# A change to a kernel

A Trainium2 kernel in raw Bass. Each change is traced through the code before it is run; then its result is given, and at the end why.

## The inputs

From the reference program:

~~~python
D_MODEL = 1024
BATCH = 1
SEQ = 256
DEPTH = 2
MIX_WIDTH = 2 * D_MODEL
HEAD_DIM = 128
HGRN_WIDTH = MIX_WIDTH // 2
NSA_WIDTH = MIX_WIDTH - HGRN_WIDTH
HGRN_HEADS = HGRN_WIDTH // HEAD_DIM
NSA_HEADS = NSA_WIDTH // HEAD_DIM
NSA_KV_GROUPS = 2
NSA_HEADS_PER_GROUP = NSA_HEADS // NSA_KV_GROUPS
KV_WIDTH = NSA_KV_GROUPS * HEAD_DIM
N_BRANCHES = 3
HGRN_CHUNK = 64
CMP_BLOCK = 32
CMP_STRIDE = 16
SEL_BLOCK = 64
N_SELECT = 16
WINDOW = 512
Q_BLOCK = 128
ROPE_THETA = 500000.0
ROT_DIM = HEAD_DIM // 4
NORM_EPS = 1e-6
FORCE_SCORE = 1e4
IN_SPLITS = (HGRN_WIDTH, HGRN_WIDTH, HGRN_WIDTH, HGRN_WIDTH,
             NSA_WIDTH, KV_WIDTH, KV_WIDTH, KV_WIDTH, KV_WIDTH, KV_WIDTH, KV_WIDTH,
             NSA_HEADS * N_BRANCHES, NSA_WIDTH)
IN_COLS = sum(IN_SPLITS)
CHUNK = 64
N_MEM = 256
EPS = 1e-6
NEG_INF = -1e30
RET_THETA = 10000.0
RET_HEADS = 4
RET_DK = 64
RET_DV = 128
MLA_HEADS = 8
MLA_Q_RANK = 256
MLA_KV_RANK = 128
MLA_NOPE = 64
MLA_ROPE = 32
MLA_DV = 64
def setup_inputs(seed=0):
    out = dict(first_inputs(seed))
    for name, value in second_inputs(seed + 1).items():
        if name != "x":
            out[name + "_2"] = value
    return out
def setup_inputs(seed=0):
    import zlib
    import numpy as np
    out = dict(_drawn_inputs(seed))
    spreads = {}
    factors = {'cmp_pos_k': 8.0,
     'cmp_b1_k': 8.0,
     'cmp_b1_v': 8.0,
     'mla_q_norm_2': 8.0,
     'mla_kv_norm_2': 5.565,
     'diff_lambda_2': 4.69}
    for name, (base, spread) in spreads.items():
        noise = np.random.default_rng([zlib.crc32(name.encode()), seed]).standard_normal(out[name].shape)
        drawn = base * np.exp(spread * noise) if base else spread * noise
        out[name] = __import__('jax').numpy.asarray(drawn.astype(out[name].dtype))
    for name, factor in factors.items():
        out[name] = (out[name] * factor).astype(out[name].dtype)
    return out
~~~

## The kernel

This version passes the check below. Parts that the changes do not touch are left out, as marked.

~~~python
import math
from contextlib import ExitStack
import numpy as np
import concourse.bass as bass
from concourse import mybir
F32 = mybir.dt.float32
F32R = mybir.dt.float32r
I32 = mybir.dt.int32
ALU = mybir.AluOpType
ACT = mybir.ActivationFunctionType
AX = mybir.AxisListType.X
P = 128
# ... lines 13 to 34 left out
    at = 0
# ... lines 36 to 49 left out
    end = np.arange(15) * 16 + 31
# ... lines 51 to 75 left out
CONSTS, COLS, FIXED = const_table()
# ... lines 77 to 81 left out
    def mark(self, sem, *names, by=1):
        self.count[sem.name] = self.count.get(sem.name, 0) + by
        for name in names:
            self.place[name] = (sem, self.count[sem.name])
        return sem, by
    def at(self, name):
        return self.place[name] if self.final else (None, 1)
    def last(self, sem):
        return sem, self.count[sem.name]
# ... lines 91 to 93 left out
    def wait_ge(self, sem, value):
        if sem is not None and self.seen.get(sem.name, 0) < value:
            self.seen[sem.name] = value
            self.eng.wait_ge(sem, value)
class Mute:
    def then_inc(self, sem, by):
        return self
    def wait_ge(self, sem, value):
        return self
# ... lines 103 to 109 left out
        self.prod = sem("s_prod")
        self.turned = sem("s_turned")
        self.attn = sem("s_attn")
# ... lines 113 to 120 left out
        self.vout = sem("s_vout")
        self.vstat = sem("s_vstat")
        self.vstep = sem("s_vstep")
# ... lines 124 to 136 left out
        self.i, self.ap, self.r, self.after = i, ap, r, after
# ... lines 138 to 140 left out
    def take(self):
        return Slot(*self.bufs.pop(0))
    def give(self, slot, *events):
        self.bufs.append((slot.i, slot.ap, slot.r, events))
class Piece:
    def __init__(self, i, src, k, n, cut):
        self.i, self.slot, self.src, self.k, self.n, self.cut = i, i % NRAW, src, k, n, cut
# ... lines 148 to 151 left out
        self.pairs, self.hi, self.lo = pairs, {}, {}
# ... lines 153 to 161 left out
def h3(ap, n):
    return ap.rearrange("p (h d) -> p h d", h=n)
def bc(ap, n):
    return ap.unsqueeze(2).to_broadcast([ap.shape[0], ap.shape[1], n])
# ... lines 166 to 173 left out
G_PRE, G_LB, G_F1, G_MIX, G_F2, G_CR, G_ON, G_BK, G_BV, G_QN, G_KN, G_PK, G_PV = (
    0, 16, 32, 64, 96, 128, 176, 178, 180, 182, 186, 192, 256)
TAB, TAB_LN = "exp_and_others", "natural_log_exp_and_others"
class Memory:
    def __init__(self, nc, ctx):
        def sb(name, shape, dt=F32):
            return ctx.enter_context(nc.sbuf_tensor(name, shape, dt))
# ... lines 181 to 188 left out
        self.swap = sb("swap", [P, 1024])
        self.gpost = sb("gpost", [P, 1024])
# ... lines 191 to 196 stand in the diff
        o, n = COLS[name]
# ... lines 198 to 204 stand in the diff
        if more == "align":
# ... lines 206 to 211 stand in the diff
        while live and plan.work < goal:
            step = next(side, "end")
            live = step != "end"
            if step == "rest":
                break
        yield
    yield from side
# ... lines 219 to 230 stand in the diff
        self.steps, self.work = [], 0
        self.U = Shelf([(m.units[:, i, :], m.units_r[:, i, :]) for i in range(NUNIT)])
        self.B = Shelf([(b[:, :], None) for b in m.banks])
        self.at = 0
        self.used, self.made, self.cuts = [], [], []
        self.n_split = self.n_ended = 0
        self.hold = True
        self.flip = 0
        self.n = 0
    def do(self, kind, **how):
        self.steps.append((kind, how))
# ... lines 242 to 265 left out
    def split_next(self, need=False):
# ... lines 267 to 284 left out
    def piece(self, src, k, n, cut=True):
# ... lines 286 to 292 left out
    def weight(self, w, r0, k, c0, n):
        per = min(k, PIECE // n)
        parts = []
        for k0 in range(0, k, per):
            some = min(per, k - k0)
            parts.append((k0, self.piece(rows(w, r0 + 128 * k0, some, c0, n), some, n)))
        return parts
# ... lines 300 to 303 left out
    def pairs(self, n):
        return Rows([(self.U.take(), self.U.take()) for _ in range(n)])
    def give_pairs(self, h, *events):
        for hi, lo in h.pairs:
            self.U.give(hi, *events)
            self.U.give(lo, *events)
# ... lines 310 to 316 left out
    def mm_tok(self, name, w, h, banks, k0=0, first=True, last=True):
        for pi, (kk0, p) in enumerate(w):
            for t in range(2):
                self.tok(name, p, t, banks[t], h, k0 + kk0, first and pi == 0, last and pi == len(w) - 1)
                yield 0
# ... lines 322 to 326 left out
        for pi, (k0, p) in enumerate(w):
# ... lines 328 to 342 left out
    def turn(self, name, src, need, dst, t, gains=None, scal=None, h=None):
# ... lines 344 to 357 left out
    def copy(self, name, need, dst, src, eng=None, after=()):
        self.do("copy", name=name, need=need, dst=dst, src=src, eng=eng or self.other(), after=after)
        return ("copied", name)
    def silu(self, name, need, dst, src, after=()):
        self.do("silu", name=name, need=need, dst=dst, src=src, after=after)
        return ("silu", name)
    def rope(self, name, need, src, dst, nh, hd, o, hf, tab, after=(), ready=()):
# ... lines 365 to 369 left out
    def scores(self, name, need, nh, L, of, steps, bias, scale):
        per = 512 // max(L, 128)
        u = self.U.take()
        p3 = u.ap[:, 0:nh * L].rearrange("p (h l) -> p h l", h=nh)
# ... lines 374 to 380 left out
        mx, sm = self.st(nh), self.st(nh)
        self.do("soft", name=name, nh=nh, p3=p3, mx=mx, sm=sm, scored=("scored", name, q))
        return u, p3, sm, ("soft", name)
    def turned(self, name, u, p3, nh, nkey, need, rows_=P):
        res = []
        for j in range(nkey):
            bank, w, eng = self.B.take(), self.U.take(), self.other()
            self.work += nh * rows_
            self.do("keys", name=name, j=j, nh=nh, p3=p3, need=need, rows_=rows_, bank=bank, dst=w, eng=eng)
            self.B.give(bank, ("keyed", name, j))
# ... lines 391 to 400 stand in the diff
    def head_rms(self, name, need, bank, nh, d, half=False):
        tmp = self.U.take()
        ss = self.st(nh)
# ... lines 404 to 408 left out
        ss = self.st(1)
# ... lines 410 to 412 left out
        tmp, made = row
        self.turn(name, tmp.ap, [made], None, t, gains=gains, h=h)
        self.U.give(tmp, ("turnp", name, 1))
class Seam:
    def __init__(self, plan, name, gain_order, yb=None, gsrc=None, half=False, norm=True):
        self.plan, self.name, self.yb, self.half, self.norm = plan, name, yb, half, norm
# ... lines 419 to 428 left out
    def turn(self, t):
        plan, name = self.plan, f"{self.name}.x{t}"
# ... lines 431 to 441 left out
            self.row[t] = plan.norm_a(f"{self.name}.n{t}", plan.xt[t].ap, [plan.x_made[t]])
# ... lines 443 to 451 stand in the diff
                    seam.turn_row0()
                if t:
# ... lines 454 to 461 stand in the diff
        seam.turn_row0()
    seam.turn(1)
# ... lines 464 to 466 left out
def make_plan(A, m, order):
    plan = Plan(A, m, order)
    U, B, do, st = plan.U, plan.B, plan.do, plan.st
    cst, gT = m.cst, m.gT
# ... lines 471 to 473 left out
    plan.xt = [U.take(), U.take()]
    plan.x_made = [("x_in",), ("x_in",)]
    plan.gp_used = None
# ... lines 477 to 484 left out
    bank = B.take()
# ... lines 486 to 500 left out
    def tables():
# ... lines 502 to 526 left out
        for tab, o, hf in (("ret", 0, 32), ("mla", 32, 16), ("dif", 48, 8)):
            for t in range(2):
# ... lines 529 to 534 stand in the diff
        def jobs():
            return [(f"{N}.kv{br}", plan.weight(w_in, 0, 8, c0, 512), [B.take(), B.take()])
                    for br, c0 in enumerate((5632, 6144))]
        made = []
        h = yield from begin(plan, seam, lambda: made.extend(jobs()) or made)
        early = [j[2] for j in made]
        def proj_tok(name, c0, n):
            banks = [[B.take()], [B.take()]]
            yield from plan.mm_tok(name, plan.weight(w_in, 0, 8, c0, n), h, banks)
            return [(banks[t][0], ("prod", name, t)) for t in range(2)]
        def proj_ch(name, c0, n):
# ... lines 546 to 551 stand in the diff
        for br in range(2):
            for t in range(2):
# ... lines 554 to 559 left out
                B.give(b, r)
# ... lines 561 to 571 stand in the diff
            for br in range(2):
                b = B.take()
                plan.work += 512
                do("k_turn", name=(N, br), ksrc=ksrc.ap, br=br, need=k_made, bank=b)
                c = plan.copy(f"{N}.kT{br}", [("k_turn", N, br)], kT.ap[:, br * 512:br * 512 + 512], b.ap,
                              after=kT.after)
# ... lines 578 to 585 stand in the diff
                rt = []
                for t, (b, pr) in enumerate((yield from proj_tok(f"{N}.q{g}", 4096 + 512 * g, 512))):
# ... lines 588 to 592 left out
                qrows.append((qs, rt))
# ... lines 594 to 610 stand in the diff
                posg = (G_PK if which == 0 else G_PV) + 32 * l
# ... lines 612 to 618 stand in the diff
                                   False)
# ... lines 620 to 642 left out
                if which == 0:
# ... lines 644 to 649 left out
                    plan.work += 30
# ... lines 651 to 666 stand in the diff
            plan.work += 3 * 8 * 256 + 512
# ... lines 668 to 671 left out
            do("gate_turn", name=N, src=u.ap, bank=b2, dst=both_gates)
            U.give(u, ("gate_turn", N))
# ... lines 674 to 694 stand in the diff
                    if br == 0:
                        krhs, k_need, bias = kcs[:, g * 16:g * 16 + 15], kc_made, cst(f"cmp{t}")
# ... lines 697 to 699 left out
                    q3 = h3(qT[g].ap, 4)
                    def of(hh, j, krhs=krhs, q3=q3, t=t):
# ... lines 702 to 744 stand in the diff
            tl, tc = U.take(), U.take()
# ... lines 746 to 772 left out
            yield from both(gate_f(), query())
            st_["qf", hg] = (q_, k_, bb, key[0], made_q[-1], ("key", H), ("log_key", H))
# ... lines 775 to 781 stand in the diff
                b = B.take()
# ... lines 783 to 787 left out
            def level(lev):
                R = U.take()
# ... lines 790 to 796 stand in the diff
                if li + depth < 8:
# ... lines 798 to 800 left out
                if lev == 128:
# ... lines 802 to 804 left out
                    a01x = plan.copy(f"{H}.a01", [("pairs", H, lev, 0)], a01.ap[:, 0:512], b.ap, "act", a01.after)
                    B.give(b, a01x)
                    U.give(R, ("pairs", H, lev, 0))
                else:
# ... lines 809 to 813 left out
                    old = lev
                    U.give(R, ("pairs", H, lev, 1))
# ... lines 816 to 868 stand in the diff
        N = f"{which}{l}"
        made = []
# ... lines 871 to 908 left out
        yb = [[B.take(), B.take()], [B.take(), B.take()]]
# ... lines 910 to 919 left out
        nxt = Seam(plan, f"{N}.y", gain_order, yb, A[f"{which}_norms_2"][l, 1:2, :], half=True, norm=norm)
        end = Rows(quads[4].pairs + quads[5].pairs)
# ... lines 922 to 927 left out
    def mixing(l, seam, mk):
        w_in = A["w_in_2"][l]
        N = f"m{l}"
        first_cols = ((1536, 416), (0, 512))
        made = []
# ... lines 933 to 945 left out
        def mla_in():
# ... lines 947 to 949 left out
            for t, (b, pr) in enumerate((yield from proj(1536, 416))):
                tmp = U.take()
                ss = st(2)
                M = f"{N}.l{t}"
# ... lines 954 to 970 left out
            for t in range(2):
# ... lines 972 to 974 left out
                for g in range(2):
                    M = f"{N}.qb{t}{g}"
# ... lines 977 to 1001 left out
            for what, src, dst in (("q", qs, qT), ("k", ks, kT)):
                for t in range(2):
                    for g in range(2):
                        b = B.take()
                        M = f"{N}.{what}T{t}{g}"
# ... lines 1007 to 1015 left out
        def mla():
# ... lines 1017 to 1020 left out
            def group(g):
                for t in range(2):
                    L = P * (t + 1)
                    M = f"{N}.a{g}{t}"
                    def of(i, j, t=t, L=L):
                        return (h3(qT[g].ap[0:96, :], 4)[:, i, t * P:t * P + P], h3(kT[g].ap[0:96, :], 4)[:, i, 0:L])
# ... lines 1027 to 1044 left out
        def diff():
# ... lines 1046 to 1077 left out
            def tile(t):
# ... lines 1079 to 1081 left out
                    def of(i, j, jj=jj):
                        return (h3(qT.ap[64 * jj:64 * jj + 64, :], 4)[:, i, t * P:t * P + P],
                                h3(kT.ap[64 * jj:64 * jj + 64, :], 4)[:, i, 0:L])
# ... lines 1085 to 1088 left out
                D = f"{N}.dd{t}"
# ... lines 1090 to 1162 left out
        g_made = [[], [], []]
# ... lines 1164 to 1192 left out
        acc = [U.take(), U.take()]
# ... lines 1194 to 1223 left out
        sT = plan.pairs(2)
# ... lines 1225 to 1228 left out
    def out_proj(name, wd, sT, turn, gsrc):
        yb = [[B.take(), B.take()], [B.take(), B.take()]]
        nxt = Seam(plan, name, gain_order, yb, gsrc)
# ... lines 1232 to 1239 stand in the diff
        N = f"k{l}"
        mm_ = [U.take(), U.take()]
# ... lines 1242 to 1250 left out
        kT, vv, k_made, v_made = kv
# ... lines 1252 to 1274 left out
        N = f"x{l}"
        seam.turn(1)
        kT, vv, k_made, v_made = kv
# ... lines 1278 to 1280 left out
        for _ in range(4):
# ... lines 1282 to 1291 left out
        qT = [U.take(), U.take()]
        q_made = [[], []]
# ... lines 1294 to 1309 left out
            def of(i, j, t=t):
                k = 2 * i + j
                return quad(qT[k // 4].ap)[:, k % 4, t * P:t * P + P], quad(kT[k // 4].ap)[:, k % 4, :]
# ... lines 1313 to 1315 left out
        for u_ in (*qT, *kT):
# ... lines 1317 to 1345 left out
    seam = Seam(plan, "in", gain_order)
    seam.turn(0)
    for l in range(2):
        seam = drive(first_layer(l, seam))
    do("load_swap", which=1, used=[("decay", "a1.h1")])
    for l in range(2):
        seam = drive(ffn(l, seam, "ffn1"))
        kv = ([], [], [], [])
        mk = mem_kv(l, kv)
        seam = drive(mixing(l, seam, mk))
        seam = drive(cross(l, seam, mk, kv))
        seam = drive(ffn(l, seam, "ffn2", norm=l == 0))
# ... lines 1358 to 1360 left out
def tensor_program(pe, m, s, ev, steps):
    hold, at, mark = Held(pe), ev.at, ev.mark
# ... lines 1363 to 1414 left out
    def turn(name, q, src, need, bank, **_):
        for n in (*need, *bank.after):
            hold.wait_ge(*at(n))
        for i in range(4):
            k = 4 * q + i
            turned = pe.transpose(bank.ap[:, i * P:i * P + P], src[:, k * P:k * P + P], ident)
        turned.then_inc(*mark(s.turned, ("turnp", name, q)))
    def scores(name, need, q, n, L, of, steps, bank, **_):
        for e in (*need, *bank.after):
            hold.wait_ge(*at(e))
        for i in range(n):
            for j in range(steps):
                left, right = of(q + i, j)
                score = pe.matmul(bank.ap[:, i * L:i * L + L], left, right, start=j == 0, stop=j == steps - 1,
                                  skip_group_check=True)
        score.then_inc(*mark(s.attn, ("scores", name, q)))
    def keys(name, j, nh, p3, need, rows_, bank, **_):
        for n in (*need, *bank.after):
            hold.wait_ge(*at(n))
# ... lines 1434 to 1447 stand in the diff
            hold.wait_ge(*at(n))
        for t in range(2):
            for g in range(2):
                i = (2 * br + t) * 256 + g * P
                turned = pe.transpose(bank.ap[:, g * 256 + t * P:g * 256 + t * P + P], ksrc[:, i:i + P], ident)
        turned.then_inc(*mark(s.turned, ("k_turn", *name)))
    def cmp_1(name, p, half, e4, bank, **_):
# ... lines 1455 to 1462 left out
        product.then_inc(*mark(s.prod, ("wdone", p.i), *([("cmp_1", name)] if half else [])))
# ... lines 1464 to 1509 left out
    def same(name, t, need, k_, q_, bank, **_):
# ... lines 1511 to 1515 left out
        score.then_inc(*mark(s.attn, ("pairs", name, 0, t)))
    def across(name, R, bank, **_):
# ... lines 1518 to 1522 left out
        for i in range(4):
            score = pe.matmul(bank.ap[:, i * P:i * P + P], r3[:, i, 0:P], r3[:, i, P:256], start=True, stop=True,
                              skip_group_check=True)
        score.then_inc(*mark(s.attn, ("pairs", name, 128, 0)))
    def within(name, lev, t, R, bank, **_):
# ... lines 1528 to 1532 left out
        for i in range(4):
# ... lines 1534 to 1544 stand in the diff
            product = pe.matmul(bank.ap[:, i * P:i * P + P], AT[:, i * P:i * P + P], vh[t][:, c0:c0 + P], start=t == 0,
                                stop=True, skip_group_check=True)
        product.then_inc(*mark(s.attn, ("hgrn_v", name, t)))
    def latent_turn(name, src, bank, **_):
# ... lines 1549 to 1551 left out
        for i in range(3):
            turned = pe.transpose(bank.ap[:, i * P:i * P + P], src[:, i * P:i * P + P], ident)
        turned.then_inc(*mark(s.turned, ("latent_turn", name)))
    def mla_q(name, p, need, qaT, t, g, bank, **_):
# ... lines 1556 to 1562 left out
        product.then_inc(*mark(s.prod, ("mla_q", name), *([("wdone", p.i)] if t and g else [])))
# ... lines 1564 to 1617 left out
    hold, at, mark, last = Held(act), ev.at, ev.mark, ev.last
# ... lines 1619 to 1624 left out
    def turn(name, q, bank, dst, t, scal, eng, **_):
        if eng == "act":
            hold.wait_ge(*at(("turnp", name, q)))
            for n in dst.after:
                hold.wait_ge(*at(n))
            if scal is not None:
                hold.wait_ge(*at(("gT",)))
            act.activation(seen(dst.ap, t), quad(bank.ap), ACT.Copy, scale=1.0 if scal is None else scal).then_inc(
                *mark(s.acopy, ("turned", name, q)))
# ... lines 1634 to 1639 left out
    def copy(name, need, dst, src, eng, after, **_):
        if eng == "act":
            for n in (*need, *after):
                hold.wait_ge(*at(n))
            act.activation(dst, src, ACT.Copy).then_inc(*mark(s.acopy, ("copied", name)))
    def silu(name, need, dst, src, after, **_):
        for n in (*need, *after):
            hold.wait_ge(*at(n))
        act.activation(dst, src, ACT.Tanh, bias=0.0, scale=0.5).then_inc(*mark(s.gate, ("tanh", name)))
    def gates(name, need, dst, src, after=(), **_):
# ... lines 1650 to 1652 left out
        act.activation(dst, src, ACT.Tanh, bias=0.0, scale=0.5).then_inc(*mark(s.gate, ("gates", *name)))
# ... lines 1654 to 1769 left out
def vector_program(dve, m, s, ev, steps):
    hold, at, mark, last = Held(dve), ev.at, ev.mark, ev.last
    gT = m.gT
# ... lines 1773 to 1776 left out
        dve.tensor_copy(gT[:, 192:320], bank.ap[:, 192:320]).then_inc(*mark(s.vout, ("gT",)))
# ... lines 1778 to 1781 left out
    def turn(name, q, bank, dst, t, gains, eng, **_):
        if eng == "dve":
            hold.wait_ge(*at(("turnp", name, q)))
            for n in dst.after:
                hold.wait_ge(*at(n))
            if gains is not None:
                hold.wait_ge(*at(("gT",)))
                dve.tensor_tensor(seen(dst.ap, t), quad(bank.ap), bc(gains[:, 4 * q:4 * q + 4], P), ALU.mult).then_inc(
                    *mark(s.vout, ("turned", name, q)))
            else:
                dve.tensor_copy(seen(dst.ap, t), quad(bank.ap)).then_inc(*mark(s.vout, ("turned", name, q)))
# ... lines 1793 to 1797 left out
    def copy(name, need, dst, src, eng, after, **_):
        if eng == "dve":
            for n in (*need, *after):
                hold.wait_ge(*at(n))
            dve.tensor_copy(dst, src).then_inc(*mark(s.vout, ("copied", name)))
    def silu(name, dst, src, **_):
        hold.wait_ge(*at(("tanh", name)))
        dve.scalar_tensor_tensor(out=dst, in0=dst, scalar=1.0, in1=src, op0=ALU.add, op1=ALU.mult).then_inc(
            *mark(s.vout, ("silu", name)))
# ... lines 1807 to 1956 left out
    def cmp_rows(name, src, e4, posg, need, after, **_):
        for n in (*need, *after):
            hold.wait_ge(*at(n))
        for g in range(2):
            blocks = src[:, g * 256:g * 256 + 256].rearrange("p (n l) -> p l n", l=16)
            for half in range(2):
                done = dve.tensor_tensor(e4[:, 16 * half:16 * half + 16, g, :], blocks[:, :, half:half + 15],
                                         bc(gT[:, posg + 16 * half:posg + 16 * half + 16], 15), ALU.add)
        done.then_inc(*mark(s.vout, ("cmp_rows", name)))
    def cmp_turn(name, bank, bias, hb, **_):
        hold.wait_ge(*at(("cmp_turn", name)))
        hold.wait_ge(*at(("gT",)))
        dve.tensor_scalar(hb, bank.ap[:, 0:30], bias, None, ALU.add).then_inc(*mark(s.vout, ("cmp_bias", name)))
# ... lines 1970 to 1972 left out
    def gate_turn(name, bank, dst, **_):
# ... lines 1974 to 2006 stand in the diff
        for n in k_.after:
            hold.wait_ge(*at(n))
        dve.scalar_tensor_tensor(out=k_.ap[:, sl], in0=bank.ap, scalar=0.0, in1=tl.ap[:, sl], op0=ALU.max,
                                 op1=ALU.add).then_inc(*mark(s.vout, ("softplus_f", name, q)))
# ... lines 2011 to 2014 left out
    def bounded(name, phase, k_, tl, tc, bounds, **_):
        lnlb, ln1m = bounds
        if phase == 0:
            hold.wait_ge(*at(("bounds", 3)))
            hold.wait_ge(*at(("softplus_f", name, 1)))
            dve.tensor_tensor(h3(k_.ap, 4), h3(k_.ap, 4), bc(ln1m, 256), ALU.subtract).then_inc(
                *mark(s.vout, ("sp_bounded", name)))
            hold.wait_ge(*at(("logf", name, 1)))
            dve.tensor_tensor(h3(tc.ap, 4), h3(tc.ap, 4), bc(ln1m, 256), ALU.add).then_inc(*mark(s.vstep))
# ... lines 2024 to 2033 left out
            dve.tensor_tensor(tc.ap, tc.ap, tl.ap, ALU.add).then_inc(*mark(s.vout, ("bounded", name)))
# ... lines 2035 to 2089 left out
        dve.tensor_tensor(cs, cs, bank.ap, ALU.mult).then_inc(*mark(s.vout, ("hgrn_out", name, t)))
# ... lines 2091 to 2173 left out
    def branch(name, need, gate, bank, acc, tmp, after, old, **_):
        for n in (*need, *after):
            hold.wait_ge(*at(n))
        if tmp is None:
            dve.scalar_tensor_tensor(out=acc, in0=gate, scalar=1.0, in1=bank.ap, op0=ALU.add, op1=ALU.mult).then_inc(
                *mark(s.vout, ("gated", *name), ("branch", *name)))
        else:
            dve.scalar_tensor_tensor(out=tmp, in0=gate, scalar=1.0, in1=bank.ap, op0=ALU.add, op1=ALU.mult).then_inc(
                *mark(s.vout, ("gated", *name)))
            hold.wait_ge(*last(s.vout))
            hold.wait_ge(*at(old))
            dve.tensor_tensor(acc, acc, tmp, ALU.add).then_inc(*mark(s.vout, ("branch", *name)))
    def normed(name, need, sm, p3, L, **_):
        hold.wait_ge(*at(need))
        dve.reciprocal(sm, sm).then_inc(*mark(s.vstep))
        hold.wait_ge(*last(s.vstep))
        dve.tensor_tensor(p3, p3, bc(sm, L), ALU.mult).then_inc(*mark(s.vout, ("normed", name)))
# ... lines 2191 to 2197 stand in the diff
    tiles["lambda"] = lambda_
    for kind, how in steps:
# ... lines 2200 to 2202 left out
    hold, at, mark = Held(pool), ev.at, ev.mark
# ... lines 2204 to 2216 left out
    def copy(name, need, dst, src, eng, after, **_):
        if eng == "pool":
            for n in (*need, *after):
                hold.wait_ge(*at(n))
            pool.tensor_copy(dst, src).then_inc(*mark(s.pstep, ("copied", name)))
# ... lines 2222 to 2242 left out
    hold, at, mark = Held(sp), ev.at, ev.mark
# ... lines 2244 to 2277 left out
        c0 = FIXED + 1024 * which
# ... lines 2279 to 2297 left out
        order, _ = make_plan(A, m, None)
        _, steps = make_plan(A, m, order)
# ... lines 2300 to 2342 left out
~~~

## The check

Each version is built for the chip and then run in the instruction-level simulator with its race detector on. The run must end, and the outputs must be finite and agree with the reference within bounds. A version can fail by a data race, a semaphore race, a deadlock, NaN or inf, wrong values, a read of memory that it has not written, or a refusal by the build. The simulator fills memory that was never written with NaN and refuses most reads of bytes that still belong to an earlier tile.

## Change 1, to the kernel above

~~~diff
--- before.py
+++ after.py
@@ -191,6 +191,7 @@
         self.stat = sb("stat", [P, NSTAT])
         self.gT = sb("gT", [P, 320])
         self.halfs = sb("halfs", [P, 16])
+        self.short_keys = sb("short_keys", [P, 288])
         self.ropes = sb("ropes", [P, 2, 224])
         self.banks = [ctx.enter_context(nc.psum_tensor(f"bank{i}", [P, 512], F32)) for i in range(8)]
     def cst(self, name):
@@ -198,7 +199,7 @@
         return self.consts[:, o:o + n]
     def gain(self, c, n=8):
         return self.gT[:, c:c + n]
-def weave(plan, main, side, us):
+def weave(plan, main, side, us=None):
     live = True
     step = None
     for more in main:
@@ -206,6 +207,10 @@
             while live and step == 0:
                 step = next(side, "end")
                 live = step != "end"
+            yield
+            continue
+        if more == "stuck":
+            assert live and next(side, "end") != "end"
             yield
             continue
         goal = plan.work + (us if more is None else more) * 2400
@@ -219,12 +224,17 @@
 def both(*gens):
     gens = list(gens)
     while gens:
+        went = False
         for g in list(gens):
             more = next(g, "end")
             if more == "end":
                 gens.remove(g)
-            else:
+                went = True
+            elif more != "stuck":
+                went = True
                 yield more
+        if not went:
+            yield "stuck"
 class Plan:
     def __init__(self, A, m, order):
         self.A, self.m, self.order = A, m, order
@@ -391,10 +401,11 @@
             res.append((w, h3(w.ap[0:rows_, 0:nh * P], nh), ("keyed", name, j)))
         self.U.give(u, ("turnk", name, nkey - 1))
         return res
-    def pv(self, name, res, nh, of, vd, need):
-        bank = self.B.take()
+    def pv(self, name, res, nh, of, vd, need, bank=None, first=True, last=True):
+        bank = bank or self.B.take()
         self.work += 4 * nh * len(res) * vd
-        self.do("pv", name=name, res=[(w3, made) for _, w3, made in res], nh=nh, of=of, vd=vd, need=need, bank=bank)
+        self.do("pv", name=name, res=[(w3, made) for _, w3, made in res], nh=nh, of=of, vd=vd, need=need, bank=bank,
+                first=first, last=last)
         for w, _, _ in res:
             self.U.give(w, ("pv", name))
         return bank, ("pv", name)
@@ -443,9 +454,11 @@
         if t:
             plan.hold = False
             plan.pump()
-def tail(plan, seam, ws, mid=None, first=False):
+def tail(plan, seam, ws, first=False, before=None):
     for t in range(2):
         for wi, (w, k0, h) in enumerate(ws):
+            if before and (t, wi) in before:
+                before[t, wi]()
             for pi, (kk0, p) in enumerate(w):
                 end = wi == len(ws) - 1 and pi == len(w) - 1
                 if t and end and seam.norm:
@@ -454,8 +467,8 @@
                     plan.hold = end
                 plan.tok(seam.name, p, t, seam.yb[t], h, k0 + kk0, first and wi == 0 and pi == 0, end)
         if t == 0:
-            if mid:
-                mid()
+            if before and "mid" in before:
+                before["mid"]()
             seam.turn(0)
 def begin(plan, seam, make_jobs):
     if seam.h is None:
@@ -529,6 +542,7 @@
                 yield 0
                 do("rope_table", key=(tab, t), ang=ang, t=t, o=o, hf=hf, tab=ROPE[tab, t])
         U.give(ang, ("rope_table", "dif", 1))
+    short_free = []
     def first_layer(l, seam):
         w_in, w_out = A["w_in"][l], A["w_out"][l]
         N = f"a{l}"
@@ -546,6 +560,7 @@
             banks = [B.take() for _ in range(n // 256)]
             yield from plan.mm_ch(name, plan.weight(w_in, 0, 8, c0, n), h, banks)
             return [(b, ("prod", name, q)) for q, b in enumerate(banks)]
+        st_ = {}
         kT, vv = U.take(), U.take()
         k_made, v_made = [], []
         ksrc = U.take()
@@ -561,11 +576,7 @@
                 v_made.append(c)
                 k_made.append(r)
             yield
-        cc = U.take()
-        for q, (b, pr) in enumerate((yield from proj_ch(f"{N}.c", 5120, 512))):
-            cc_made = plan.copy(f"{N}.cc{q}", [pr], cc.ap[:, q * 512:q * 512 + 512], b.ap, "dve", cc.after)
-            B.give(b, cc_made)
-        qT = [U.take(), U.take()]
+        qT = []
         q_made = [None, None]
         kT_made = []
         def k_turn():
@@ -578,8 +589,14 @@
                 B.give(b, c)
                 kT_made.append(c)
             U.give(ksrc, ("k_turn", N, 1))
-        def q_side():
-            k_turn()
+        cc_made = []
+        def cmp_proj():
+            st_["cc"] = cc = U.take()
+            for q, (b, pr) in enumerate((yield from proj_ch(f"{N}.c", 5120, 512))):
+                c = plan.copy(f"{N}.cc{q}", [pr], cc.ap[:, q * 512:q * 512 + 512], b.ap, "dve", cc.after)
+                B.give(b, c)
+            cc_made.append(c)
+        def q_proj():
             qrows = []
             for g in range(2):
                 qs = U.take()
@@ -594,17 +611,19 @@
                 if g:
                     q_turn(0, *qrows[0])
             yield from gate_proj()
-            yield from nz_proj(0)
             q_turn(1, *qrows[1])
         def q_turn(g, qs, rt):
+            qT.append(U.take())
             q_made[g] = []
             for t in range(2):
                 q_made[g] += plan.turn(f"{N}.qT{g}{t}", qs.ap[:, t * 512:t * 512 + 512], [rt[t]], [qT[g]], t)
             U.give(qs, ("turnp", f"{N}.qT{g}1", 0))
-        kcm = U.take()
-        kcs, vcs = kcm.ap[:, 0:32], kcm.ap[:, 64:320]
+        kcs, vcs = m.short_keys[:, 0:32], m.short_keys[:, 32:288]
         kc_made = []
         def compress():
+            while not cc_made:
+                yield "stuck"
+            cc, cc_end = st_["cc"], cc_made[0]
             for which in range(2):
                 C = f"{N}.cmp{which}"
                 w1, w2 = (A["cmp_w1_k"][l], A["cmp_w2_k"][l]) if which == 0 else (A["cmp_w1_v"][l], A["cmp_w2_v"][l])
@@ -612,7 +631,7 @@
                 e = U.take()
                 e4 = e.ap[:, 0:960].rearrange("p (l g n) -> p l g n", l=32, g=2)
                 do("cmp_rows", name=C, src=cc.ap[:, which * 512:which * 512 + 512], e4=e4, posg=posg,
-                   need=[cc_made, ("gT",)], after=e.after)
+                   need=[cc_end, ("gT",)], after=e.after)
                 b = B.take()
                 for half in range(2):
                     p = plan.piece(w1[2048 * half:2048 * half + 2048, :].rearrange("(l d) n -> d l n", d=P), 16, P,
@@ -651,16 +670,16 @@
                     do("kc_turn", name=C, src=kr.ap, need=r, bank=b)
                     U.give(kr, ("kc_turn", C))
                     c = plan.copy(f"{C}.kc", [("kc_turn", C)], kcs.rearrange("p (g n) -> p g n", g=2)[:, :, 0:15],
-                                  b.ap[:, 0:32].rearrange("p (g n) -> p g n", g=2)[:, :, 0:15], "dve", kcm.after)
+                                  b.ap[:, 0:32].rearrange("p (g n) -> p g n", g=2)[:, :, 0:15], "dve", tuple(short_free))
                 else:
-                    c = plan.copy(f"{C}.vc", [("cmp_2", C)], vcs[0:15, :], b.ap[0:15, 0:256], "dve", kcm.after)
+                    c = plan.copy(f"{C}.vc", [("cmp_2", C)], vcs[0:15, :], b.ap[0:15, 0:256], "dve", tuple(short_free))
                 B.give(b, c)
                 kc_made.append(c)
             U.give(cc, ("cmp_rows", f"{N}.cmp1"))
         both_gates = st(48)
         gates = [both_gates[:, 0:24], both_gates[:, 24:48]]
-        nz = [U.take(), U.take()]
-        g_made, nz_made = ("gates_scaled", N), [[], []]
+        nz = []
+        g_made, nz_made = ("gates_scaled", N), {}
         def gate_proj():
             ((_, p),) = plan.weight(w_in, 0, 8, 6656, 24)
             b, u, b2 = B.take(), U.take(), B.take()
@@ -674,21 +693,19 @@
             B.give(b2, g_made)
             yield
         def nz_proj(c):
+            if c == 0:
+                nz.extend([U.take(), U.take()])
             for t, (b, pr) in enumerate((yield from proj_tok(f"{N}.z{c}", 6680 + 512 * c, 512))):
                 s = plan.silu(f"{N}.nz{c}{t}", [pr], nz[t].ap[:, 512 * c:512 * c + 512], b.ap, nz[t].after)
                 B.give(b, s)
-                nz_made[t].append(s)
+                nz_made[c, t] = s
             yield
-        yield from weave(plan, compress(), q_side(), 9.0)
-        cat_n = nz
-        cat_made = [[], []]
-        accs = U.take()
+        cat_made = {}
         ends = []
         def nsa(g):
-            acc = accs.ap[:, 512 * g:512 * g + 512]
-            c = None
+            while q_made[g] is None or len(kc_made) < 2:
+                yield "stuck"
             for t in range(2):
-                old = c
                 for br in range(3):
                     S_ = f"{N}.s{g}{t}{br}"
                     L = 15 if br == 0 else (t + 1) * P
@@ -702,43 +719,46 @@
                         return q3[:, hh, t * P:t * P + P], krhs
                     u, p3, sm, soft = plan.scores(S_, [*q_made[g], *k_need], 4, L, of, 1, bias, P ** -0.5)
                     yield
-                    res = plan.turned(S_, u, p3, 4, 1 if br == 0 else t + 1, [soft], 15 if br == 0 else P)
+                    do("nsa_gate", name=S_, need=[soft, g_made], sm=sm, gsel=h3(gates[t], 8)[:, 4 * g:4 * g + 4, br],
+                       p3=p3, L=L, some=br > 0)
+                    res = plan.turned(S_, u, p3, 4, 1 if br == 0 else t + 1, [("gated_p", S_)], 15 if br == 0 else P)
                     yield
                     def vf(j, hh, br=br):
                         if br == 0:
                             return vcs[0:15, g * P:g * P + P]
                         i = 2 * (br - 1) + j
                         return vv.ap[:, i * 256 + g * P:i * 256 + g * P + P]
-                    b, pr = plan.pv(S_, res, 4, vf, P, [*v_made, *kc_made])
-                    do("nsa_out", name=S_, need=[soft, g_made], product=pr, sm=sm,
-                       gsel=h3(gates[t], 8)[:, 4 * g:4 * g + 4, br], bank=b, acc=acc, first=br == 0, old=old,
-                       after=accs.after)
-                    B.give(b, ("nsa_out", S_))
-                    old = ("nsa_out", S_)
+                    acc, pr = plan.pv(S_, res, 4, vf, P, [*v_made, *kc_made], None if br == 0 else acc, br == 0, br == 2)
                     yield
+                while (g, t) not in nz_made:
+                    yield "stuck"
                 c = ("cat", N, g, t)
-                do("nsa_cat", name=c, need=[old, *nz_made[t]], dst=cat_n[t].ap[:, g * 512:g * 512 + 512], acc=acc)
-                cat_made[t].append(c)
+                do("nsa_cat", name=c, need=[pr, nz_made[g, t]], dst=nz[t].ap[:, g * 512:g * 512 + 512], bank=acc)
+                B.give(acc, c)
+                cat_made[g, t] = c
             U.give(qT[g], pr)
             ends.append(pr)
-        cat_h_made = [[], []]
-        st_ = {}
-        def hgrn_proj():
-            vh, sz = [U.take(), U.take()], [U.take(), U.take()]
-            vt, zt = [[], []], [[], []]
-            for c in range(2):
-                for t, (b, pr) in enumerate((yield from proj_tok(f"{N}.hv{c}", 2048 + 512 * c, 512))):
-                    s = plan.copy(f"{N}.hv{c}{t}", [pr], vh[t].ap[:, c * 512:c * 512 + 512], b.ap, after=vh[t].after)
-                    B.give(b, s)
-                    vt[t].append(s)
-                yield
-            for c in range(2):
-                for t, (b, pr) in enumerate((yield from proj_tok(f"{N}.hz{c}", 3072 + 512 * c, 512))):
-                    s = plan.silu(f"{N}.hz{c}{t}", [pr], sz[t].ap[:, c * 512:c * 512 + 512], b.ap, sz[t].after)
-                    B.give(b, s)
-                    zt[t].append(s)
-                yield
-            st_["v"], st_["z"] = (vh, vt), (sz, zt)
+            if len(ends) == 2:
+                for u_ in (kT, vv):
+                    U.give(u_, *ends)
+                short_free[:] = ends
+        cat_h_made = {}
+        def hgrn_v(hg):
+            vh = U.take()
+            made = []
+            for t, (b, pr) in enumerate((yield from proj_tok(f"{N}.hv{hg}", 2048 + 512 * hg, 512))):
+                made.append(plan.copy(f"{N}.hv{hg}{t}", [pr], vh.ap[:, t * 512:t * 512 + 512], b.ap, after=vh.after))
+                B.give(b, made[-1])
+            st_["v", hg] = vh, made
+            yield
+        def hgrn_z(hg):
+            sz = U.take()
+            made = []
+            for t, (b, pr) in enumerate((yield from proj_tok(f"{N}.hz{hg}", 3072 + 512 * hg, 512))):
+                made.append(plan.silu(f"{N}.hz{hg}{t}", [pr], sz.ap[:, t * 512:t * 512 + 512], b.ap, sz.after))
+                B.give(b, made[-1])
+            st_["z", hg] = sz, made
+            yield
         def hgrn_qf(hg):
             H = f"{N}.h{hg}"
             k_, bb = U.take(), U.take()
@@ -775,7 +795,6 @@
         def hgrn_heads(hg):
             H = f"{N}.h{hg}"
             q_, sp, bb, kk, qx, kx, bx = st_["qf", hg]
-            (vh, vt), (sz, zt) = st_["v"], st_["z"]
             aa, a01 = U.take(), U.take()
             AT = [aa.ap[:, 0:512], aa.ap[:, 512:1024]]
             for t in range(2):
@@ -790,7 +809,7 @@
                 do("level", name=H, lev=lev, R=R, bb=bb, sp=sp, q_=q_, bx=bx, qx=qx)
                 return lev, R
             levels = (128, 64, 32, 16, 8, 4, 2, 1)
-            depth = 1 + hg
+            depth = 1
             coming = [level(lev) for lev in levels[:depth]]
             old = 0
             for li in range(8):
@@ -816,53 +835,83 @@
             U.give(q_, ("level_q", H, 1))
             U.give(sp, ("from_k", H, 1))
             U.give(bb, ("from_k", H, 1), ("from_q", H, 1))
+            while ("v", hg) not in st_ or ("z", hg) not in st_:
+                yield "stuck"
+            (vh, vt), (sz, zt) = st_["v", hg], st_["z", hg]
             for t in range(2):
                 b = B.take()
                 plan.work += (8 if t else 4) * 512
-                do("hgrn_v", name=H, t=t, hg=hg, AT=AT[t], a01=a01.ap, vh=[v.ap for v in vh], bank=b,
-                   need=[*vt[t], *(vt[0] if t else ()), ("attn", H, 1, t), *([a01x] if t else [])])
+                do("hgrn_v", name=H, t=t, AT=AT[t], a01=a01.ap, vh=[vh.ap[:, 0:512], vh.ap[:, 512:1024]], bank=b,
+                   need=[vt[t], *(vt[0:1] if t else ()), ("attn", H, 1, t), *([a01x] if t else [])])
                 ss, r = plan.head_rms(f"{H}.o{t}", [("hgrn_v", H, t)], b, 4, P, half=True)
-                do("hgrn_out", name=H, t=t, need=[r, *zt[t]], product=("hgrn_v", H, t), ss=ss, bank=b,
-                   cs=sz[t].ap[:, hg * 512:hg * 512 + 512])
+                do("hgrn_out", name=H, t=t, need=[r, zt[t]], product=("hgrn_v", H, t), ss=ss, bank=b,
+                   cs=sz.ap[:, t * 512:t * 512 + 512])
                 B.give(b, ("hgrn_out", H, t))
-                cat_h_made[t].append(("hgrn_out", H, t))
+                cat_h_made[hg, t] = ("hgrn_out", H, t)
                 yield
             U.give(aa, ("hgrn_v", H, 1))
             U.give(a01, ("hgrn_v", H, 1))
-            if hg == 1:
-                for t in range(2):
-                    U.give(vh[t], ("hgrn_v", H, 1))
-        def proj_all():
+            U.give(vh, ("hgrn_v", H, 1))
+            st_["done", hg] = True
+        def recurrence():
+            yield from hgrn_heads(0)
+            while ("qf", 1) not in st_:
+                yield "stuck"
+            yield from hgrn_heads(1)
+        def projections():
+            yield from cmp_proj()
+            k_turn()
+            yield from q_proj()
+            yield from hgrn_v(0)
+            yield from hgrn_z(0)
+            while ("done", 0) not in st_:
+                yield "rest"
+            yield from hgrn_qf(1)
+            yield from nz_proj(0)
             yield from nz_proj(1)
-            yield from hgrn_proj()
-        streams = [nsa(0), nsa(1)] + ([tables()] if l == 0 else [])
-        yield from weave(plan, both(*streams), proj_all(), 1.6)
-        for u_ in (kT, vv, kcm):
-            U.give(u_, *ends)
-        U.give(accs, *cat_made[0], *cat_made[1])
+            yield from hgrn_v(1)
+            yield from hgrn_z(1)
+            plan.give_pairs(h, ("prod", f"{N}.hz1", 1))
+        def turn_h(hg, t):
+            plan.turn(f"{N}.hT{hg}{t}", st_["z", hg][0].ap[:, t * 512:t * 512 + 512], [cat_h_made[hg, t]], None, t,
+                      scal=gT[:, G_ON + l:G_ON + l + 1], h=h_T[hg])
+            if t:
+                U.give(st_["z", hg][0], ("turnp", f"{N}.hT{hg}1", 0))
+        def turn_n(g):
+            n_T.append(plan.pairs(1))
+            for t in range(2):
+                plan.turn(f"{N}.nT{g}{t}", nz[t].ap[:, g * 512:g * 512 + 512], [cat_made[g, t]], None, t, h=n_T[g])
+                if g:
+                    U.give(nz[t], ("turnp", f"{N}.nT{g}{t}", 0))
+        h_T, n_T = [], []
+        yb = []
+        def out_early():
+            while len(cat_made) < 4:
+                yield "rest"
+            h_T.append(plan.pairs(1))
+            for t in range(2):
+                turn_h(0, t)
+            yb.extend([[B.take(), B.take()], [B.take(), B.take()]])
+            yield from plan.mm_tok(f"{N}.oh0", plan.weight(w_out, 0, 4, 0, 1024), h_T[0], yb, last=False)
+            plan.give_pairs(h_T[0], ("prod", f"{N}.oh0", 1))
+            turn_n(0)
+            yield from plan.mm_tok(f"{N}.on0", plan.weight(w_out, 1024, 4, 0, 1024), n_T[0], yb, first=False,
+                                   last=False)
+            plan.give_pairs(n_T[0], ("prod", f"{N}.on0", 1))
+            turn_n(1)
+        def fill():
+            yield from projections()
+            yield from out_early()
         yield from hgrn_qf(0)
-        yield from weave(plan, hgrn_heads(0), hgrn_qf(1), 2.5)
-        plan.give_pairs(h, ("prod", f"{N}.h1.f", 1), ("prod", f"{N}.h1.q", 1))
-        n_T = plan.pairs(2)
-        for t in range(2):
-            plan.turn(f"{N}.nT{t}", cat_n[t].ap, cat_made[t], None, t, h=n_T)
-            U.give(cat_n[t], ("turnp", f"{N}.nT{t}", 1))
-        yb = [[B.take(), B.take()], [B.take(), B.take()]]
-        def out_n():
-            for q in range(2):
-                yield from plan.mm_tok(f"{N}.on{q}", plan.weight(w_out, 1024 + 512 * q, 4, 0, 1024), n_T, yb, k0=4 * q,
-                                       first=q == 0, last=False)
-        yield from weave(plan, hgrn_heads(1), out_n(), 2.0)
-        plan.give_pairs(n_T, ("prod", f"{N}.on1", 1))
-        h_T = plan.pairs(2)
-        cat_h = st_["z"][0]
-        def turn_h(t):
-            plan.turn(f"{N}.hT{t}", cat_h[t].ap, cat_h_made[t], None, t, scal=gT[:, G_ON + l:G_ON + l + 1], h=h_T)
-            U.give(cat_h[t], ("turnp", f"{N}.hT{t}", 1))
-        turn_h(0)
+        streams = [compress(), nsa(0), nsa(1), recurrence()] + ([tables()] if l == 0 else [])
+        yield from weave(plan, both(*streams), fill(), 2.0)
+        h_T.append(plan.pairs(1))
         nxt = Seam(plan, f"{N}.y", gain_order, yb, A["post_norm"][l:l + 1, :])
-        tail(plan, nxt, [(plan.weight(w_out, 512 * q, 4, 0, 1024), 4 * q, h_T) for q in range(2)], lambda: turn_h(1))
-        plan.give_pairs(h_T, ("prod", nxt.name, 1))
+        tail(plan, nxt, [(plan.weight(w_out, 1536, 4, 0, 1024), 0, n_T[1]),
+                         (plan.weight(w_out, 512, 4, 0, 1024), 0, h_T[1])],
+             before={(0, 1): lambda: turn_h(1, 0), (1, 0): lambda: turn_h(1, 1)})
+        plan.give_pairs(n_T[1], ("prod", nxt.name, 1))
+        plan.give_pairs(h_T[1], ("prod", nxt.name, 1))
         return nxt
     def ffn(l, seam, which, norm=True):
         w13, w2 = A[f"{which}_w13_2"][l], A[f"{which}_w2_2"][l]
@@ -1232,8 +1281,8 @@
         turn(0)
         plan.hold = False
         plan.pump()
-        tail(plan, nxt, [(plan.weight(wd, 512 * q, 4, 0, 1024), 4 * q, sT) for q in range(2)], lambda: turn(1),
-             first=True)
+        tail(plan, nxt, [(plan.weight(wd, 512 * q, 4, 0, 1024), 4 * q, sT) for q in range(2)], first=True,
+             before={"mid": lambda: turn(1)})
         plan.give_pairs(sT, ("prod", name, 1))
         return nxt
     def mem_kv(l, kv):
@@ -1434,14 +1483,14 @@
         for i in range(nh):
             turned = pe.transpose(bank.ap[0:rows_, i * P:i * P + P], p3[:, i, j * P:j * P + rows_], ident)
         turned.then_inc(*mark(s.turned, ("turnk", name, j)))
-    def pv(name, res, nh, of, vd, need, bank, **_):
+    def pv(name, res, nh, of, vd, need, bank, first, last, **_):
         for n in (*need, *bank.after):
             hold.wait_ge(*at(n))
         for i in range(nh):
             for j, (w3, made) in enumerate(res):
                 hold.wait_ge(*at(made))
-                product = pe.matmul(bank.ap[:, i * vd:i * vd + vd], w3[:, i, :], of(j, i), start=j == 0,
-                                    stop=j == len(res) - 1, skip_group_check=True)
+                product = pe.matmul(bank.ap[:, i * vd:i * vd + vd], w3[:, i, :], of(j, i),
+                                    start=first and i == j == 0, stop=last and j == len(res) - 1, skip_group_check=True)
         product.then_inc(*mark(s.attn, ("pv", name)))
     def k_turn(name, ksrc, br, need, bank, **_):
         for n in (*need, *bank.after):
@@ -1534,11 +1583,11 @@
             score = pe.matmul(bank.ap[:, i * P:i * P + P], r3[:, i, t * P:t * P + P], r3[:, i, t * P:t * P + P],
                               start=True, stop=True, skip_group_check=True)
         score.then_inc(*mark(s.attn, ("pairs", name, lev, t)))
-    def hgrn_v(name, t, hg, AT, a01, vh, bank, need, **_):
+    def hgrn_v(name, t, AT, a01, vh, bank, need, **_):
         for n in (*need, *bank.after):
             hold.wait_ge(*at(n))
         for i in range(4):
-            c0 = hg * 512 + i * P
+            c0 = i * P
             if t:
                 pe.matmul(bank.ap[:, i * P:i * P + P], a01[:, i * P:i * P + P], vh[0][:, c0:c0 + P], start=True,
                           stop=False, skip_group_check=True)
@@ -1974,33 +2023,21 @@
         hold.wait_ge(*at(("gate_turn", name)))
         dve.tensor_scalar(dst, bank.ap[:, 0:48], 0.25, 0.25, ALU.mult, ALU.add).then_inc(
             *mark(s.vout, ("gates_scaled", name)))
-    def nsa_out(name, need, product, sm, gsel, bank, acc, first, old, after, **_):
+    def nsa_gate(name, need, sm, gsel, p3, L, some, **_):
         hold.wait_ge(*at(need[0]))
-        dve.tensor_scalar(sm, sm, 1e-30, None, ALU.max).then_inc(*mark(s.vstep))
-        hold.wait_ge(*last(s.vstep))
+        if not some:
+            dve.tensor_scalar(sm, sm, 1e-30, None, ALU.max).then_inc(*mark(s.vstep))
+            hold.wait_ge(*last(s.vstep))
         dve.reciprocal(sm, sm).then_inc(*mark(s.vstep))
         hold.wait_ge(*last(s.vstep))
         hold.wait_ge(*at(need[1]))
         dve.tensor_tensor(sm, sm, gsel, ALU.mult).then_inc(*mark(s.vstep))
         hold.wait_ge(*last(s.vstep))
-        hold.wait_ge(*at(product))
-        if old:
-            hold.wait_ge(*at(old))
-        for n in after:
-            hold.wait_ge(*at(n))
-        if first:
-            dve.tensor_tensor(h3(acc, 4), h3(bank.ap, 4), bc(sm, P), ALU.mult).then_inc(
-                *mark(s.vout, ("nsa_out", name)))
-        else:
-            for hh in range(4):
-                a1 = acc[:, hh * P:hh * P + P]
-                done = dve.scalar_tensor_tensor(out=a1, in0=bank.ap[:, hh * P:hh * P + P], scalar=sm[:, hh:hh + 1],
-                                                in1=a1, op0=ALU.mult, op1=ALU.add)
-            done.then_inc(*mark(s.vout, ("nsa_out", name)))
-    def nsa_cat(name, need, dst, acc, **_):
+        dve.tensor_tensor(p3, p3, bc(sm, L), ALU.mult).then_inc(*mark(s.vout, ("gated_p", name)))
+    def nsa_cat(name, need, dst, bank, **_):
         for n in need:
             hold.wait_ge(*at(n))
-        dve.tensor_tensor(dst, acc, dst, ALU.mult).then_inc(*mark(s.vout, name))
+        dve.tensor_tensor(dst, bank.ap, dst, ALU.mult).then_inc(*mark(s.vout, name))
     def forget(name, q, bank, k_, tl, tc, **_):
         sl = slice(q * 512, q * 512 + 512)
         hold.wait_ge(*at(("softplus", name, q)))
@@ -2191,7 +2228,7 @@
     tiles = dict(setup=setup, split=split, turn=turn, turn_split=turn_split, copy=copy, silu=silu, rope=rope,
                  scores=scores, soft=soft, keys=keys, head_rms=head_rms, norm=norm, post=post, bounds=bounds,
                  angles=angles, rope_table=rope_table, cmp_rows=cmp_rows, cmp_turn=cmp_turn, half=half,
-                 gate_turn=gate_turn, nsa_out=nsa_out, nsa_cat=nsa_cat, forget=forget, bounded=bounded,
+                 gate_turn=gate_turn, nsa_gate=nsa_gate, nsa_cat=nsa_cat, forget=forget, bounded=bounded,
                  decay=decay, log_key=log_key, same=same, level=level, within=within, hgrn_out=hgrn_out, glu=glu, glu_split=glu_split,
                  latent=latent, latent_turn=latent_turn, mla_out=mla_out, diff_mix=diff_mix, diff_out=diff_out,
                  ret_scores=ret_scores, ret_out=ret_out, branch=branch, normed=normed)
~~~

### Trace

1. The diff, in order:
- `Memory` gains `short_keys` [P, 288], which is 1152 bytes per partition.
- `weave` and `both` learn a "stuck" value.
- `pv` takes `bank`, `first`, `last`.
- `tail` takes a `before` dict in place of `mid`.
- `cc` and its projection move into `cmp_proj`, and `qT` is taken in `q_turn`.
- `kcs`/`vcs` move from a unit to `short_keys`, guarded by `short_free`.
- `nz_made` and `cat_made` become dicts.
- `nsa` accumulates three branches in one PSUM bank. `nsa_gate` replaces `nsa_out`, and `nsa_cat` reads the bank.
- The hgrn `v` and `z` units are held per head group instead of per token tile.
- One weave runs all streams against `fill()`. The output projection is split into four row groups.
- `pe.pv` changes its `start` flag, and `hgrn_v` drops `hg`.

2. The `pv` flag is `start=first and i == j == 0`. For branch 0 (nh=4, one key tile) the start sits on head 0, columns 0:128. The Trainium skill's PSUM page says such a matmul clears the bits of the whole 2 KiB bank over the written quadrants. The output has 128 partitions, so all four quadrants clear. Heads 1, 2, 3 then write columns 128:512 without start and overwrite. Branch 1 has `first` false: bits are set on all 512 columns, so it adds. Branch 2 adds too, and its last j carries stop. Would a second group in the bank disturb this? `acc` stays taken until `B.give(acc, c)`, so no other step holds it.

3. Other callers of `pv` use the defaults. Head 0 clears, heads i>0 write disjoint columns `i*vd`, and j=1 adds onto the bit that j=0 set. The arithmetic is the same as one start per head.

4. Is gating before the product equal? The old code scaled the product by `gate/sum` per query row. The new one does `p3 *= bc(sm, L)` with p3 [P, 4, L], L=15, 128 or 256, and queries on partitions. The scaling commutes with the transpose and the sum over keys. The clamp at 1e-30 stays for branch 0, where `some` is False. Branches 1 and 2 include the query's own key, so the sum after max subtraction should be positive.

5. Waits in `nsa_gate`: `soft` comes first. The clamp, reciprocal and gate multiply each increment `s.vstep` and are followed by a wait on `last(s.vstep)`. The p3 multiply comes after the last of them. `keys` now needs `("gated_p", S_)`, which that multiply marks, so PE cannot transpose old p. The unit is returned on the last `turnk`.

6. Can DVE wait on its own later step? `nsa_gate` needs `gates_scaled`, made by `gate_turn`, also on DVE. `nsa(0)` may start once `q_made[0]` is set and two `kc_made` exist. After `q_turn(0, ...)` in trip g=1 the next statement is `yield from gate_proj()`, whose printed yield follows `do("gate_turn")`. So, as `nsa(0)` also yields between `scores` and `nsa_gate` and `weave` then advances the side, `gate_turn` precedes any `nsa_gate` in the step list. `nsa_cat` needs `nz_made[g, t]`, and the loop with "stuck" holds it until that silu is emitted.

7. Can the planner spin or assert? At the start `compress` is stuck on `cc_made`, both nsa streams on q, and `recurrence` works. Each "stuck" advances the side once. The side rests on `("done", 0)` only after `hgrn_v(0)` and `hgrn_z(0)` are recorded, so `hgrn_heads(0)` can finish. `qf 1`, nz 0, nz 1, v 1 and z 1 follow without a rest on a flag. The second rest waits for four `cat_made`, and by then q, kc and nz all exist. No pair of stuck and rest closes on itself, and the side ends only after every flag the streams test is set.

8. `both` when one generator ends: `went` becomes True, so no false "stuck" is yielded that round. With the list empty the loop exits.

9. `short_keys`: in layer 0 `short_free` is empty, and the columns are written by the two copies before `kc_made` has two entries. `kcs` writes 0:15 of each 16 and the scores read `g*16:g*16+15`. `vcs` writes rows 0:15 and `pv` reads rows 0:15. Nothing unwritten is read. In layer 1 the copies wait on `ends`, the last `pv` of both groups. Those follow all scores on PE, and matmuls complete in program order per the Trainium skill's TensorE page.

10. `kT` and `vv` go back when the second nsa stream ends, with both events. `qT[g]` goes back on its last `pv`. The `cc` unit goes back on `cmp_rows` of which=1, the second DVE reader.

11. The hgrn v unit: tile t is at columns `t*512`. `vh=[0:512, 512:1024]` with `c0=i*P` gives 0, 128, 256, 384, which matches the per-group layout. For t=1 the needs are `vt[1]` and `vt[0:1]`, so both copies are covered whichever engine made them. `sz` uses the same slices, and `hgrn_out` needs `zt[t]`. It is transposed by `turn_h` after `cat_h_made[hg, t]` and returned after t=1.

12. Output rows: `oh0` uses rows 0:512 with `h_T[0]`, `on0` rows 1024:1536 with `n_T[0]`, and the tail rows 1536:2048 with `n_T[1]` and 512:1024 with `h_T[1]`. Each group appears once. Only `oh0` has `first` true. In the tail, key (0, 1) turns h tile 0 before its first read, and (1, 0) turns tile 1 before (1, 1) reads it. `n_T[1]` is turned at the end of `out_early`, inside the weave.

13. `h` returns on `("prod", hz1, 1)`, after gates, q, f, nz and v on the same PE queue. `nz[t]` returns after the g=1 transpose, which follows the g=0 transpose.

14. Banks live in the plan: two `acc`, one compress bank, one or two for the recurrence and two for a projection fit in eight. When `yb` takes four, all `cat_made` exist, so both accs are free. The unit count NUNIT and the SBUF total stand in left-out lines. The change drops `accs` and `kcm` and halves the v and z units held at once, but runs streams together. A shortage cannot be shown.

15. Nothing found leads to a failure. The riskiest new access is the three-branch accumulation in a shared bank. It is closed by `start=first and i == j == 0` together with the exclusive hold of `acc` until `nsa_cat`. What remains open is the unprinted unit budget, so the forecast is a pass.

Verdict before the run: it passes the check (chance of passing: 80 in 100).

### Result

The version passed the check. It also gave the right result on a Trainium2 chip.

## Why change 1 passed

A near version deadlocked:

~~~text
DeadlockException: Deadlock detected!
simulate(): machine quiescent with 46 timeline(s) still parked — deadlock:
  core 0 I-108: parked on SemWait { wait: SyncWait { sync_type: semaphore, id: 100, ant_name: Some("s_prod"), wait_mode: sem_ge_imm, wait_value: Some(45), wait_reg: None }, receive_overhead_ns: 0 }
  core 0 I-1271: parked on SemWait { wait: SyncWait { sync_type: semaphore, id: 127, ant_name: Some("s_slot3"), wait_mode: sem_ge_imm, wait_value: Some(64), wait_reg: None }, receive_overhead_ns: 4 }
[cut]
~~~

From that version to this one:

~~~diff
--- before.py
+++ after.py
@@ -671,7 +671,7 @@
                     U.give(kr, ("kc_turn", C))
                     c = plan.copy(f"{C}.kc", [("kc_turn", C)], kcs.rearrange("p (g n) -> p g n", g=2)[:, :, 0:15],
-                                  b.ap[:, 0:32].rearrange("p (g n) -> p g n", g=2)[:, :, 0:15], "dve", short_free)
+                                  b.ap[:, 0:32].rearrange("p (g n) -> p g n", g=2)[:, :, 0:15], "dve", tuple(short_free))
                 else:
-                    c = plan.copy(f"{C}.vc", [("cmp_2", C)], vcs[0:15, :], b.ap[0:15, 0:256], "dve", short_free)
+                    c = plan.copy(f"{C}.vc", [("cmp_2", C)], vcs[0:15, :], b.ap[0:15, 0:256], "dve", tuple(short_free))
                 B.give(b, c)
                 kc_made.append(c)
@@ -1491,5 +1491,5 @@
                 hold.wait_ge(*at(made))
                 product = pe.matmul(bank.ap[:, i * vd:i * vd + vd], w3[:, i, :], of(j, i),
-                                    start=first and j == 0, stop=last and j == len(res) - 1, skip_group_check=True)
+                                    start=first and i == j == 0, stop=last and j == len(res) - 1, skip_group_check=True)
         product.then_inc(*mark(s.attn, ("pv", name)))
     def k_turn(name, ksrc, br, need, bank, **_):
~~~

The easiest place to break is `short_free`. `plan.copy` stores `after` in a step. The engine programs walk those steps only when planning is complete, and by then `short_free[:] = ends` has run in both layers. `tuple(short_free)` takes the contents at planning time: empty for layer 0, layer 0's last `pv` events for layer 1.

The near version stored the list itself. By emission every one of these copies carried layer 1's `ends`, so layer 0's `kc` copy on DVE waited for layer 1's last `pv` steps, which need layer 1's `kc` copy, and that copy stands later in DVE's own program. That cycle comes from the code. The printed part of the message, two of 46 parked timelines, shows only waits on `s_prod` at 45 and `s_slot3` at 64, likely downstream of it; the pair is not named.

The near version also had `start=first and j == 0`. By the Trainium skill's PSUM page, a `first_mm` matmul clears the bits of the whole 2 KiB bank. Head 3's start would leave heads 0 to 2 with clear bits, so branch 1 would overwrite their branch 0 sums. `i == j == 0` clears once per accumulation. The deadlock came first, so that wrong result is not run.

The trace in hindsight. The forecast was right. Step 2 decided the PSUM half soundly. Step 9 had the right waits, "in layer 0 `short_free` is empty", but never quoted `tuple(short_free)`, the snapshot that makes this true, and step 15 ranked only the bank. Step 14 is false in "halves the v and z units held at once": `sz` of group 0 is kept until `turn_h(0, 1)` in `out_early`, after `hgrn_v(1)` and `hgrn_z(1)`, so three units are held against four before. Its bank count leaves out the score and transpose banks and is a guess. The unit budget rested on left-out lines; the pass settles that it suffices.

To carry over. When a planner stores arguments for emission later, check whether a list passed into a step is changed afterwards. When several products accumulate in one PSUM bank over the same quadrants across steps, check that only the first matmul there carries `start`.
